# A change to a kernel

A Trainium2 kernel in raw Bass. Each change is traced through the code before it is run; then its result is given, and at the end why.

## The inputs

From the reference program:

~~~python
D_MODEL = 1024
BATCH = 1
SEQ = 512
DEPTH = 2
CHUNK = 64
N_MIXERS = 2
N_MLSTM = (DEPTH + 1) // 2
N_DIFF = DEPTH // 2
M_HEADS = 4
M_DK = D_MODEL // M_HEADS
M_DV = D_MODEL // M_HEADS
M_CONV = 4
M_IN_COLS = 2 * M_HEADS * M_DK + 2 * M_HEADS * M_DV + 2 * M_HEADS
D_HEADS = 8
D_HD = D_MODEL // (2 * D_HEADS)
D_VD = 2 * D_HD
D_IN_COLS = 3 * D_HEADS * D_VD
Q_BLOCK = 128
REL_BUCKETS = 32
REL_MAX_DIST = 128
D_FF = 2816
FFN_CONV = 3
LN_EPS = 1e-5
DEEPNORM_ALPHA = (2.0 * DEPTH) ** 0.25
DEEPNORM_BETA = (8.0 * DEPTH) ** -0.25
CTX_LEN = 256
GRID_W = 64
HEAD_DIM = 64
N_HEADS = D_MODEL // HEAD_DIM
CONV_CH = D_MODEL // 2
FOURIER_CH = D_MODEL // 2
FOURIER_GROUP = 64
CONV_WIDTH = 3
WIN_ROWS = 8
WIN_COLS = 16
D_FF_2 = 4 * D_MODEL
N_MOD = 6
EPS = 1e-6
_drawn_inputs = setup_inputs
def setup_inputs(seed=0):
    out = dict(first_inputs(seed))
    for name, value in second_inputs(seed + 1).items():
        if name != "x":
            out[name + "_2"] = value
    return out
def setup_inputs(seed=0):
    import zlib
    import numpy as np
    out = dict(_drawn_inputs(seed))
    spreads = {}
    factors = {'m_conv_b': 8.0,
     'm_norm_g': 8.0,
     'd_norm_g': 8.0,
     'f_conv_b': 5.436,
     'ctx_2': 24.464,
     'norm_mix_g_2': 5.683,
     'norm_mlp_g_2': 37.688,
     'na_q_g_2': 200.0,
     'na_k_g_2': 200.0,
     'na_rpb_2': 200.0,
     'c_ctx_2': 8.0,
     'na_w_qkv_2': 8.0,
     'na_w_out_2': 8.0}
    for name, (base, spread) in spreads.items():
        noise = np.random.default_rng([zlib.crc32(name.encode()), seed]).standard_normal(out[name].shape)
        drawn = base * np.exp(spread * noise) if base else spread * noise
        out[name] = __import__('jax').numpy.asarray(drawn.astype(out[name].dtype))
    for name, factor in factors.items():
        out[name] = (out[name] * factor).astype(out[name].dtype)
    return out
~~~

## The kernel

This version passes the check below. Parts that the changes do not touch are left out, as marked.

~~~python
from contextlib import ExitStack
import numpy as np
import concourse.bass as bass
from concourse import mybir
F32 = mybir.dt.float32
F32R = mybir.dt.float32r
ALU = mybir.AluOpType
ACT = mybir.ActivationFunctionType
AX = mybir.AxisListType.X
ds = bass.ds
P = 128
D = 1024
KT = D // P
T = 512
C = 256
TC = T + C
HALF_TC = TC // 2
# ... lines 18 to 22 left out
MH, DK = 4, 256
# ... lines 24 to 38 left out
def plan():
    phases, j0, kinds, adas = [], 0, {}, [16]
    def add(kind, n, layer, src, fill, nk=KT, ctx=False, ada=None, **more):
# ... lines 42 to 47 left out
        if ada is not None:
# ... lines 49 to 69 left out
    def mlp(layer, u_fill, h_fill, ctx, ada=None):
# ... lines 71 to 87 left out
    at, n = {}, 0
# ... lines 89 to 92 left out
        at[name] = (n, n + width)
# ... lines 94 to 105 left out
    def link(self, instruction):
        instruction.then_inc(self.semaphore, 1)
        self.count += 1
        self.engine.wait_ge(self.semaphore, self.offset + self.count)
# ... lines 110 to 115 left out
    if not (isinstance(value, int) and value <= 0):
        engine.wait_ge(semaphore, value)
def is_first(i):
    return isinstance(i, int) and i == 0
def rounds(engine, n, body, peel=False, steps=None, per=0):
    first = 0
    if peel:
        if steps:
            steps.enter(0, per)
        body(0)
        if steps:
            steps.leave(1)
        first = 1
    if n > first:
        with engine.Fori(first, n) as i:
            if steps:
                steps.enter(i - first if first else i, per)
            body(i)
            if steps:
                steps.leave(n - first)
def build(nc, a, out):
    with ExitStack() as stack:
        sem_made = {}
        def S(name):
            if name not in sem_made:
                sem_made[name] = stack.enter_context(nc.semaphore(name))
            return sem_made[name]
        KB = 1024
        base = (nc.sbuf_base + 511) // 512 * 512
        A_X = base
        A_CT = A_X + 16 * KB
# ... lines 147 to 153 stand in the diff
        A_C = A_T + 6 * KB
        def at(name, shape, offset, dtype=F32):
            return nc.alloc_sbuf_tensor_at(name, [P] + shape, dtype, offset=offset)
        XT = at("XT", [KT, T], A_X)
        CT = at("CT", [KT, C], A_CT)
        Hh = at("Hh", [KT, TC], A_B, F32R)
# ... lines 160 to 167 stand in the diff
        CSQ = at("CSQ", [C], A_U + 4 * KB)
        WH = at("WH", [4, KT, P], A_W, F32R)
        WL = at("WL", [4, KT, P], A_W + 16 * KB, F32R)
        RAW = at("RAW", [2, KT, P], A_RAW)
        ADA = at("ADA", [2, D], A_ADA)
        ADA0 = at("ADA0", [8, D], A_B + 16 * KB)
        RAW0 = [RAW[:, 0], RAW[:, 1]] + [ADA[:, u].rearrange("p (k n) -> p k n", k=KT) for u in range(2)]
        CB = at("CB", [2, D], A_CT)
        CB2 = at("CB2", [2, D], A_Y)
        AJ = at("AJ", [D], A_Y + 8 * KB)
        TT = at("TT", [2, TC], A_T)
        SB = [at("SB0", [TC], A_B + 21 * KB), at("SB1", [TC], A_B + 45 * KB)]
        UF = at("UF", [KT, TC], A_Y)
        SQ = at("SQ", [KT, T], A_U + 32 * KB)
        OH = at("OH", [KT, T], A_B, F32R)
        OL = at("OL", [KT, T], A_B + 16 * KB, F32R)
        o = A_C
        IDENT = at("IDENT", [P], o); o += 512
        MEAN = at("MEAN", [P], o); o += 512
        HALF = at("HALF", [P], o); o += 512
        TRI = at("TRI", [P], o); o += 512
        PRM = at("PRM", [NPRM], o); o += (4 * NPRM + 31) // 32 * 32
        MOD = at("MOD", [NADA, 2], o); o += 8 * NADA
        AD = at("AD", [4, 2], o); o += 32
        G2 = at("G2", [KT, 2], o); o += 64
        B2 = at("B2", [KT, 2], o); o += 64
        GATE = at("GATE", [KT, 2], o); o += 64
        COLS = at("COLS", [32], o); BSUM = at("BSUM", [2, 2], o); o += 128
        FLOOR = at("FLOOR", [16], o); o += 64
        SS = at("SS", [32], o); o += 128
        RSC = at("RSC", [32], o); BHL = at("BHL", [KT, 2, 2], o, F32R); o += 128
# ... lines 199 to 202 left out
        VX = at("VX", [4, MH, DK + 2], A_B + 32 * KB)
# ... lines 204 to 210 left out
        HN = at("HN", [4, D], A_U)
        WT = at("WT", [4, T], A_U + 40 * KB)
        PT = at("PT", [2, 4, T], A_U + 24 * KB)
        QD = at("QD", [16, T], A_B)
        VD = at("VD", [4, D], A_B + 32 * KB)
        STRIP = at("STRIP", [2, T], A_Y)
        DLAM = at("DLAM", [4 * DHD], A_Y + 4 * KB)
        DTMP = at("DTMP", [4 * DHD], A_Y + 5 * KB)
        PD = at("PD", [2, T], A_Y + 6 * KB)
        OD = at("OD", [2, 4, P], A_Y + 10 * KB)
        DSQ = at("DSQ", [P], A_Y + 14 * KB)
        ZD = at("ZD", [3, 2, T], A_U + 32 * KB)
        PTD = at("PTD", [2, T], A_U + 44 * KB)
        AXT = at("AXT", [TC], A_T)
        PRODW = T + C + 3
        APR = at("APR", [PRODW], A_Y + 12 * KB)
        ACV = at("ACV", [PRODW], A_Y + 16 * KB)
        FTT = at("FTT", [T // 2 + C // 2], A_Y)
        FP = at("FP", [TC], A_Y + 3 * KB)
        FG = at("FG", [6, 2 * P], A_Y + 6 * KB)
        YF = at("YF", [TC], A_Y + 20 * KB)
        FOD = at("FOD", [2, P], A_Y + 23 * KB)
        OH2 = at("OH2", [KT, TC], A_B, F32R)
        OL2 = at("OL2", [KT, TC], A_B + 24 * KB, F32R)
        DCS = at("DCS", [2 * P], A_ADA)
        DX = at("DX", [6, 2, P], A_ADA + KB)
        QN = at("QN", [KT, T], A_CT)
        QNl = at("QNl", [KT, T], A_CT, F32R)
        OHN = at("OHN", [KT, T], A_CT, F32R)
        VN = at("VN", [9, D], A_B + 8 * KB)
        KN = at("KN", [KT, TC], A_B + 44 * KB)
        KNl = at("KNl", [KT * TC + C], A_B + 44 * KB, F32R)
        OLN = at("OLN", [KT, TC], A_B + 44 * KB, F32R)
        NSQ = at("NSQ", [TC], A_B + 68 * KB)
        NRS = at("NRS", [2, TC], A_ADA)
        KNh = at("KNh", [2 * TC + C], A_T, F32R)
        QNh = at("QNh", [2, T], A_U, F32R)
        ZP = at("ZP", [3, 2, T], A_U + 4 * KB)
# ... lines 249 to 256 stand in the diff
        BANK += [stack.enter_context(nc.psum_tensor(f"bank{b}", [P, T], F32)) for b in range(4, 8)]
        def banks_of(p):
            if p["kind"] == "res" and p["layer"] == 1:
                return (0, 1, 2, 3)
            if p["layer"] == 3 and not p["ctx"] and p["kind"] != "na_v":
                return (0, 1, 2, 3)
            return (0, 1, 4, 7) if p["layer"] < 2 else (0, 1)
        FOURIER = ((BANK[4], BANK[5]), (BANK[6], BANK[7]))
        def turned_group(n, c):
            w = 2 * P if n else 4 * P
            return FOURIER[n][c][:, 0:w].rearrange("p (b q n) -> p b q n", q=2, n=64)
        def group_of(n, c):
            return FG[:, 4 * n:4 + 2 * n].rearrange("p b (q c n) -> p b q c n", q=2, c=2)[:, :, :, c]
        VT_BANKS = (((5, 6, 3, 0), (1, 4, 7, 2)), ((0, 1, 4, 5), (6, 7, 2, 3)))
        D_BACK = (2, 3, 2, 3, 2, 3, 4, 5)
        NA_S = ((6, 7), (0, 1))
        def nv_bank(engine, half, b):
            if b < 5:
                engine.wait_ge(S("nv_bank"), 5 * half + b + 1)
            else:
                engine.wait_ge(S("pe_job"), N_V + 4 * half + 4)
        def nv_tile(half, b):
            return VN[:, NA_VTILES.index(b * P) if b < 4 else 3 + b, half * T:(half + 1) * T]
        def two(ap):
            return ap.rearrange("p (a n) -> p a n", a=2)[:, :, 0:C]
        def na_keys(t, b):
            return slice(t * TC, t * TC + 2 * (C + NA_KEY0[b]))
        def bank_of(p, u):
            b = banks_of(p)
            return BANK[b[u % len(b)]]
        def pair_of(p, u):
            return PAIR[u % 2]
        def read_of(p, u):
            if p["ctx"]:
                return pair_of(p, u)[:, P:P + T], pair_of(p, u)[:, P + T:P + TC]
# ... lines 292 to 300 left out
        def brings_ada(p, i):
            return p["ada"] is not None and (p["ada"] not in ADA_GROUPS or p["groups"][0] <= i < p["groups"][1])
# ... lines 303 to 355 left out
        def _(sp):
# ... lines 357 to 388 left out
            for dst, name in ((IDENT, "ident"), (MEAN, "mean"), (HALF, "half"), (TRI, "tri")):
                sp.dma_start(dst[:], a[name]).then_inc(S("const_land"), 16)
            pending = None
            for n, p in enumerate(phases):
                def body(i, p=p, ada_before=None):
                    for u in range(4):
                        if not (p["j0"] == 0 and is_first(i)):
                            load_raw(i * 4 + (p["j0"] + u), u % 2)
                        if ada_before is not None:
# ... lines 398 to 408 left out
            if pending is not None:
# ... lines 410 to 429 left out
        def context_pool(pool, k, tiles):
            def gain(t):
                pool.wait_ge(S("c_mul"), 8 * k + t + 1)
                u = UF[:, t, T:TC]
                pool.tensor_scalar(u, u, G2[:, t, 1:2], B2[:, t, 1:2], ALU.mult, ALU.add).then_inc(S("c_normed"), 1)
# ... lines 435 to 441 left out
        def normed_low(pool, fill):
            for t in range(KT):
                pool.wait_ge(S("uf_done"), 8 * fill + t + 1)
                pool.tensor_tensor(U1l[:, t], UF[:, t, 0:T], U1h[:, t].bitcast(F32), ALU.subtract).then_inc(S("u_ready"), 1)
        @block.gpsimd
        def _(pool):
            def lo(j, s4, s2):
                pool.wait_ge(S("hi_done"), j + 1)
                pool.tensor_tensor(WL[:, s4], RAW[:, s2], WH[:, s4].bitcast(F32), ALU.subtract)\
# ... lines 451 to 480 left out
            def neighbourhood_pool():
                def low(t):
                    pool.wait_ge(S("n_hi"), t + 1)
                    pool.tensor_tensor(QNl[:, t], QN[:, t], QNh[:, t % 2].bitcast(F32), ALU.subtract)
                    pool.tensor_tensor(KNl[:, t * TC:(t + 1) * TC], KN[:, t], KNh[:, t % 2 * TC:(t % 2 + 1) * TC].bitcast(F32),
                                       ALU.subtract).then_inc(S("n_lo"), 1)
                def out_low(t):
                    pool.wait_ge(S("o_hi"), 16 + t + 1)
                    pool.tensor_tensor(OLN[:, t, 0:T], OF[:, t % 2], OHN[:, t].bitcast(F32), ALU.subtract).then_inc(S("o_ready"), 1)
                pool.wait_ge(S("pe_job"), N_V + 5)
                pool.memset(NB[:, 0:C], 0.0).then_inc(S("n_zero"), 1)
                low(0)
                low(1)
                for t in range(KT):
                    if t + 2 < KT:
                        low(t + 2)
                    out_low(t)
            before = None
            for n, p in enumerate(phases):
# ... lines 500 to 509 left out
                idx = ends_in_ln(before) if before is not None else None
                if idx is not None and idx != 3:
# ... lines 512 to 528 left out
                behind_ln = idx is not None and idx != 3
# ... lines 530 to 551 left out
        def ffn_lo(dve, tile, pair, half):
            dve.wait_ge(S("h_hi"), pair + 1)
            dve.tensor_tensor(flat(Hl[:, ds(tile, 1), 0:T]), TA2[:, half], flat(Hh[:, ds(tile, 1), 0:T]).bitcast(F32),
                              ALU.subtract).then_inc(S("h_ready"), 1)
# ... lines 556 to 576 left out
        def load_bias(act, t):
            o = C * (1 + t % 2 * 6)
            act.dma_start(NB[:, o:o + 6 * C], a["nbias"][t]).then_inc(S(f"nb_land{t % 2}"), 16)
# ... lines 580 to 634 left out
        def neighbourhood_act(act):
# ... lines 636 to 648 left out
            for i in range(NA_N):
# ... lines 650 to 655 left out
                act.activation(flat(PTN[:, i % 2]), JUNK[:], ACT.Copy).then_inc(S("n_pt"), 1)
# ... lines 657 to 664 left out
        def after_act(act, p, ln_act, rms_act, steps):
            what = norm_after(p)
            is_last = p is phases[-1]
            if what is None:
# ... lines 669 to 676 left out
        def _(act):
# ... lines 678 to 682 left out
            def diff_act(residual):
# ... lines 684 to 688 left out
                def copy_job(j, dst, scale=1.0):
                    act.wait_ge(S("pe_job"), j + 1)
                    act.activation(dst, BANK[j % 2][:], ACT.Copy, scale=scale).then_inc(S("bank_read"), 1)
# ... lines 692 to 757 left out
            def opening_tile(t):
                act.wait_ge(S(f"ada_begin{(2 * t + 1) % 8}"), 32 * (t // 4 + 1))
                act.wait_ge(S("g2_done"), t + 1)
                act.activation(U1h[:, t], XT[:, t], ACT.Identity, bias=B2[:, t, 0:1], scale=G2[:, t, 0:1]).then_inc(S("u_hi"), 1)
                act.activation(UF[:, t, 0:T], XT[:, t], ACT.Identity, bias=B2[:, t, 0:1], scale=G2[:, t, 0:1])\
# ... lines 763 to 780 left out
            def ln_act(p, idx):
# ... lines 782 to 788 left out
                for t in range(KT):
# ... lines 790 to 793 left out
                    else:
                        act.activation(U1h[:, t], XT[:, t], ACT.Identity, bias=B2[:, t, 0:1], scale=G2[:, t, 0:1])\
                            .then_inc(S("u_hi"), 1)
                        act.activation(UF[:, t, 0:T], XT[:, t], ACT.Identity, bias=B2[:, t, 0:1], scale=G2[:, t, 0:1])\
                            .then_inc(S("uf_done"), 1)
            def context_hi(k, t):
                act.wait_ge(S("c_normed"), 8 * k + t + 1)
                act.activation(Uh[:, t, T:TC], UF[:, t, T:TC], ACT.Copy).then_inc(S("uc_hi"), 1)
            def rms_act(k, p, ctx):
# ... lines 803 to 811 left out
                for t in range(KT):
# ... lines 813 to 817 left out
                    act.activation(Uh[:, t, 0:T], UF[:, t, 0:T], ACT.Identity, bias=B2[:, t, 0:1]).then_inc(S("u_hi"), 1)
# ... lines 819 to 836 left out
            def epilogue(i, p, u):
                bank_out(i, p, u)
                if ends_in_ln(p) is not None:
                    shifted_squares(ends_in_ln(p), i, u)
            def bank_out(i, p, u):
# ... lines 842 to 856 left out
                elif kind == "vt":
                    if u == 3:
# ... lines 859 to 861 left out
                        for b in range(4):
                            src, dst = BANK[VT_BANKS[p["layer"]][i][b]][:], VD[:, b, i * T:(i + 1) * T]
                            if p["layer"] == 0:
                                src, dst = src.rearrange("p (h n) -> p h n", h=2), VX[:, b, 2 * i:2 * i + 2, 0:DK]
                            act.activation(dst, src, ACT.Copy).then_inc(S("bank_read"), 1)
# ... lines 867 to 878 left out
                elif kind == "mlp_up":
# ... lines 880 to 883 left out
                    ins = act.activation(TT[:, u % 2, 0:T], SB[u][:, 0:T] if early else bank[:], ACT.Relu,
                                         bias=BSUM[:, u, 0:1] if early else 0.0)
                    if p["ctx"]:
                        ins = act.activation(TT[:, u % 2, T:TC], SB[u][:, T:TC] if early else cbank, ACT.Relu,
                                             bias=BSUM[:, u, 1:2] if early else 0.0)
# ... lines 889 to 894 left out
                elif kind == "res2" or (kind == "down" and p["last"] and p["layer"] == 2):
# ... lines 896 to 907 left out
                    ins = act.activation(token_view(k, Uh[:, jl, 0:T]), input_view(k, XT[:, jl]), ACT.Copy, scale=G2[:, jl, 0:1])
                    if k == 1:
                        ins = act.activation(Uh[:, jl, T:TC], CT[:, jl], ACT.Copy, scale=G2[:, jl, 1:2])
# ... lines 911 to 940 left out
                elif kind in ("na_q", "na_k"):
# ... lines 942 to 944 left out
                    if kind == "na_q" and is_first(i) and u < early_jobs(p):
                        act.wait_ge(S("early_done"), 3)
                        ins = act.activation(QN[:, u], bank[:], ACT.Identity, bias=BSUM[:, u, 0:1])
# ... lines 948 to 955 left out
            for n, p in enumerate(phases):
# ... lines 957 to 971 left out
                if first(p, "ab", 2):
                    for dst, name in ((DCS, "dcs"), (DX, "dx")):
                        act.dma_start(dst[:], a[name]).then_inc(S("table_land"), 16)
# ... lines 975 to 1026 left out
                if p is phases[-1]:
                    rounds(act, n_rounds - 1, body)
                    body(n_rounds - 1)
                elif p["kind"] in ("vt", "na_v") or norm_after(p) is not None and not first(p, "res", 1):
# ... lines 1031 to 1106 left out
        def values_pe(pe, p):
            for j in range(8):
# ... lines 1109 to 1115 left out
                for kk in range(2):
# ... lines 1117 to 1119 left out
                    for b in range(4):
                        for w in (WH, WL):
                            pe.matmul(BANK[banks[b]][:], U1h[:, k, b * P:(b + 1) * P], flat(w[:, i, 4 * kk:4 * kk + 4]),
                                      start=k == 0 and w is WH, stop=False)
# ... lines 1124 to 1267 left out
        def na_values_pe(pe, p, head_norm):
            for j in range(8):
                half, i = divmod(j, 4)
                pe.wait_ge(S("lo_done"), N_V + j + 1)
                for g, (kk, b) in enumerate([(kk, b) for kk in range(2) for b in ((0, 2, 5, 4, 1, 3) if j else (0, 1, 5, 4, 2, 3))]
# ... lines 1273 to 1288 left out
                    for m, (x, w) in enumerate(((Uh, WH), (Ul, WH), (Uh, WL))):
# ... lines 1290 to 1294 left out
        def neighbourhood_pe(pe):
# ... lines 1296 to 1305 left out
            def av(i):
# ... lines 1307 to 1317 left out
                for s, tile in enumerate((7, 8, v0, v1)):
                    for c in range(2):
                        mm = pe.matmul(BANK[4][64 * c:64 * c + 64, b * P:(b + 1) * P],
                                       VN[:, tile, (2 * t + c) * NHD:(2 * t + c + 1) * NHD],
                                       PTN[:, i % 2, c, s * P:(s + 1) * P], start=s == 0, stop=s == 3)
# ... lines 1323 to 1344 left out
        def _(pe):
# ... lines 1346 to 1397 left out
            def halves(p, u):
                if p["ctx"]:
                    return pair_of(p, u)[:, P:T], pair_of(p, u)[:, T:T + HALF_TC]
                return bank_of(p, u)[:], None
            def side_by_side(p):
                xh, xl = (U1h, U1l) if p["layer"] < 2 else (Uh, Ul)
# ... lines 1404 to 1407 left out
                w0 = HALF_TC if p["ctx"] else T
                def first_half(k):
                    pe.wait_ge(S("u_hi"), p["fill"] + k + 1)
                    for u in jobs:
                        for w in (WH, WL):
                            pe.matmul(halves(p, u)[0], w[:, u, k], xh[:, k, 0:w0], start=k == 0 and w is WH, stop=False)
                    pe.wait_ge(S("u_ready"), p["fill"] + k + 1)
                    for u in jobs:
                        mm = pe.matmul(halves(p, u)[0], WH[:, u, k], xl[:, k, 0:w0], start=False, stop=k == KT - 1)
                        if k == KT - 1 and not p["ctx"]:
                            mm.then_inc(S("pe_job"), 1)
                def second_half(k, us):
                    pe.wait_ge(S("uc_ready"), p["fill"] - 32 + k + 1)
                    for u in us:
                        for m, (w, x) in enumerate(((WH, xh), (WH, xl), (WL, xh))):
                            mm = pe.matmul(halves(p, u)[1], w[:, u, k], x[:, k, HALF_TC:TC], start=k == 0 and m == 0,
# ... lines 1424 to 1442 left out
            def products(p, u, k):
                xh, xl = {"u": (U1h, U1l) if p["layer"] < 2 else (Uh, Ul), "h": (Hh, Hl),
                          "o": {2: (OH2, OL2), 3: (OHN, OLN)}.get(p["layer"], (OH, OL))}[p["src"]]
                st, en = k == inner(p)[0], k == inner(p)[-1]
                for m, (w, x) in enumerate(((WH, xh), (WH, xl), (WL, xh))):
                    if p["ctx"]:
                        for dst, c in zip(halves(p, u), (0, HALF_TC)):
                            mm = pe.matmul(dst, w[:, u, k], x[:, k, c:c + HALF_TC], start=st and m == 0, stop=en and m == 2)
                    else:
                        mm = pe.matmul(bank_of(p, u)[:], w[:, u, k], x[:, k, 0:T], start=st and m == 0, stop=en and m == 2)
# ... lines 1453 to 1473 left out
            def stream(i, p):
# ... lines 1475 to 1484 left out
                for u in range(begun, 4):
# ... lines 1486 to 1490 left out
                    for k in inner(p):
                        if k == 5 and p["kind"] == "na_k" and not (u == 0 and is_first(i)):
                            head_norm_pe(i, p, u - 1)
                        if begun and idx is not None and k == 2 and u == 2 and LN_SHIFT[idx] == 1:
# ... lines 1495 to 1498 left out
                        if k == inner(p)[-1] and idx is not None and 4 * i + u == 7:
                            ln_sums(idx)
                        elif k == inner(p)[-1] and norm_after(p) is not None and 4 * i + u == 7:
# ... lines 1502 to 1510 left out
                    if idx is not None and 4 * i + u == LN_SHIFT[idx]:
# ... lines 1512 to 1564 left out
            def products_for_the_clock(n):
                for _ in range(n):
                    pe.matmul(BANK[6][:, 0:P], MEAN[:], IDENT[:], start=True, stop=True)
            def ln_sums(idx):
                by_token, rest = (BANK[b] for b in LN_BANKS[idx][2:])
                pe.wait_ge(S("z_seven"), idx + 1)
                token_sums(BANK[1], ZS[:, 0:T], True, False)
                pe.wait_ge(S("sq_add"), 6 * idx + 6)
                token_sums(by_token, SQ[:, 0], True, False)
                pe.matmul(rest[:], MEAN[:], ZS[:, 0:T], start=True, stop=False)
                if idx == 3:
                    pe.wait_ge(S("dve_squares"), 1)
                    context_sums(BANK[3], CSQ[:], True, True).then_inc(S("cs_sum"), 1)
            def ln_pe(idx):
                by_token, rest = (BANK[b] for b in LN_BANKS[idx][2:])
                products_for_the_clock(4)
                pe.wait_ge(S("shifted"), 8 * idx + 8)
                token_sums(BANK[1], XT[:, 7], False, True).then_inc(S("d_sum"), 1)
                pe.wait_ge(S("squared"), 8 * idx + 8)
                token_sums(by_token, SQ[:, 7], False, True).then_inc(S("var_sum"), 1)
                pe.matmul(rest[:], MEAN[:], XT[:, 7], start=False, stop=True).then_inc(S("mean_sum"), 1)
                widen_tokens(idx + 1)
                products_for_the_clock(7)
            def rms_sums(k, ctx):
                pe.wait_ge(S("x_sum"), 8 * k - 1)
                token_sums(BANK[5], TT[:, 0, 0:T], True, False)
                if ctx:
                    pe.wait_ge(S("c_sum"), 8 * k - 1)
                    context_sums(BANK[7], TT[:, 0, T:TC], True, False)
            def early_tile(k, p, u, t):
                pe.wait_ge(S("gained"), 8 * (k - 1) + t + 1)
# ... lines 1596 to 1614 stand in the diff
                    for t in tiles:
                        if t == 0:
                            pe.wait_ge(S("lo_done"), p["j0"] + u + 1)
                            pe.wait_ge(S("bank_read"), p["j0"] - 1 + u if p["ctx"] else p["j0"] - 3)
                        early_tile(k, p, u, t)
                def last_sums():
                    pe.wait_ge(S("x_sq"), 8 * k)
                    token_sums(BANK[5], TT[:, 1, 0:T], False, True).then_inc(S("ms_sum"), 1)
                    if ctx:
                        pe.wait_ge(S("c_sq"), 8 * k)
                        context_sums(BANK[7], TT[:, 1, T:TC], False, True).then_inc(S("cs_sum"), 1)
                if early_jobs(p) == 2:
                    begin(0, range(2))
                    last_sums()
                    begin(1, range(1))
                    widen_tokens(5 + k)
                    begin(1, range(1, 2))
                    widen_context(k)
                    for t in range(2, 6):
# ... lines 1634 to 1642 stand in the diff
                    begin(0, range(3, 5))
                    widen_tokens(5 + k)
                    begin(0, range(5, 6))
# ... lines 1646 to 1652 stand in the diff
                    pe.wait_ge(S("const_land"), 16 * 4)
                if first(p, "res", 0):
                    mlstm_pe(pe)
                if p["kind"] == "vt":
                    values_pe(pe, p)
                    continue
                if p["kind"] == "qkd":
                    diff_pe(pe)
                    continue
                if p["kind"] == "na_v":
                    na_values_pe(pe, p, head_norm_pe)
                    continue
                if first(p, "res2", 3):
                    neighbourhood_pe(pe)
                if p["j0"] == 0:
                    rounds(pe, p["n"] // 4 - 1, lambda i, p=p: stream(i + 1, p))
                elif p["kind"] == "gate_o":
                    stream(0, p)
                    pe.wait_ge(S("bank_read"), 24)
                    pe.wait_ge(S("gate_rows"), 1)
                    for q in range(2):
                        for b in range(4):
                            mm = pe.transpose(BANK[2][:, 16 * q + 4 * b:16 * q + 4 * b + 4], GM[0:4, 1 + q, b * P:(b + 1) * P],
                                              IDENT[0:4, 0:4])
                    mm.then_inc(S("gate_cols_pe"), 1)
                    pe.wait_ge(S("table_land"), 16)
                    mlstm_gates_pe(pe, 0)
                    stream(1, p)
                elif first(p, "res", 1):
                    stream(1, p)
                elif first(p, "res", 0):
                    mixer_output(p)
                    stream(1, p)
                elif norm_after(p) is not None:
# ... lines 1687 to 1694 left out
                if what and what[0] == "ln":
                    ln_pe(what[1])
                    if what[1] == 3 and p is not phases[-1]:
# ... lines 1698 to 1714 left out
                elif what and p is not phases[-1]:
                    rms_pe(what[1], what[2], phases[n + 1])
        @block.vector
        def _(dve):
# ... lines 1719 to 1744 left out
            def ln_gains(layer, vec, idx):
# ... lines 1746 to 1748 left out
                link(dve.tensor_tensor(B2[:, :, 0:1], G2[:, :, 1:2], b, ALU.mult))
                link(dve.tensor_tensor(B2[:, :, 0:1], B2[:, :, 0:1], mod(layer, vec), ALU.add))
                link(dve.tensor_tensor(G2[:, :, 0:1], G2[:, :, 1:2], g, ALU.mult))
            def rms_gains(layer, vec, idx):
# ... lines 1753 to 1759 left out
                link(dve.tensor_copy(B2[:, :, 0:n], mod(layer, vec, 0, n)))
            dve.wait_ge(S("prm_land"), 16)
            dve.wait_ge(S("cb_ready"), 1)
            def opening_lo(t):
                dve.wait_ge(S("uf_done"), t + 1)
                dve.tensor_tensor(U1l[:, t], UF[:, t, 0:T], U1h[:, t].bitcast(F32), ALU.subtract).then_inc(S("u_ready"), 1)
            def opening_sums(k):
# ... lines 1767 to 1774 left out
                dve.tensor_tensor(B2[:, k, 0:1], AD[:, q, 0:1], prm("bada", 2 * k), ALU.add)
                dve.scalar_tensor_tensor(out=G2[:, k, 0:1], in0=AD[:, q + 1, 0:1], scalar=1.0, in1=prm("bada", 2 * (KT + k)),
                                         op0=ALU.add, op1=ALU.add).then_inc(S("g2_done"), 1)
            def opening_weight_lo(j):
                dve.wait_ge(S("hi_done"), j + 1)
                dve.tensor_tensor(WL[:, j], RAW0[j], WH[:, j].bitcast(F32), ALU.subtract).then_inc(S("lo_done"), 1)
# ... lines 1781 to 1792 left out
            dve.tensor_tensor(GWl[:], GW[:], GWh[:].bitcast(F32), ALU.subtract).then_inc(S("gate_lo"), 1)
# ... lines 1794 to 1803 left out
            def gate_rows_dve():
# ... lines 1805 to 1812 left out
                link(dve.tensor_tensor(GR[0:4, 6], GR[0:4, 4], GR[0:4, 3], ALU.subtract))
                link(dve.tensor_tensor_scan(GR[0:4, 7], GR[0:4, 6], GR[0:4, 6], 0.0, ALU.add, ALU.bypass))
                link(dve.tensor_tensor(GM[0:4, 1], GR[0:4, 0], GR[0:4, 7], ALU.subtract))
# ... lines 1816 to 1819 left out
            def conv(dst, bank, taps, weight, bias, begun=False):
                if not begun:
                    link(dve.tensor_scalar(dst, bank[:], weight(taps - 1), bias, ALU.mult, ALU.add))
                for back in range(1, taps):
                    ins = dve.scalar_tensor_tensor(out=dst[:, back:T], in0=bank[:, 0:T - back], scalar=weight(taps - 1 - back),
                                                   in1=dst[:, back:T], op0=ALU.mult, op1=ALU.add)
# ... lines 1826 to 1879 left out
            def residual(i, p, u, bank, cbank):
                jl, j = i * 4 + u, i * 4 + (p["j0"] + u)
                idx = ends_in_ln(p)
                if idx is not None and (idx, jl) != (0, 7):
# ... lines 1884 to 1892 left out
                if idx is not None and jl == 7:
# ... lines 1894 to 1914 left out
            def epilogue(i, p, u):
# ... lines 1916 to 1939 left out
                elif kind == "mlp_up":
# ... lines 1941 to 1943 left out
                    ins = dve.scalar_tensor_tensor(out=TT[:, u % 2, 0:T], in0=SB[u][:, 0:T] if early else bank[:],
                                                   scalar=BSUM[:, u, 0:1] if early else 0.0, in1=TT[:, u % 2, 0:T], op0=op, op1=ALU.mult)
                    if p["ctx"]:
                        ins = dve.scalar_tensor_tensor(out=TT[:, u % 2, T:TC], in0=SB[u][:, T:TC] if early else cbank,
                                                       scalar=BSUM[:, u, 1:2] if early else 0.0, in1=TT[:, u % 2, T:TC], op0=op, op1=ALU.mult)
                    ins.then_inc(S("early_done" if early else "bank_read"), 1)
                    dve.wait_ge(S("h_hi2"), jj + 1)
                    dve.tensor_tensor(flat(Hl[:, ds(jl, 1), 0:w]), TT[:, u % 2, 0:w], flat(Hh[:, ds(jl, 1), 0:w]).bitcast(F32),
                                      ALU.subtract).then_inc(S("h_ready"), 1)
# ... lines 1953 to 1960 left out
                elif kind == "ab":
                    if u == 0:
                        dve.wait_ge(S("f_copy"), i + 1)
                        at_least(dve, S("f_first"), 2 * i)
                        for out, x, upper in ((FP[:, 0:T], bank[:, 0:T // 2], FTT[:, 0:T // 2]),
# ... lines 1966 to 1969 left out
                            for q, op in enumerate((ALU.add, ALU.subtract)):
# ... lines 1971 to 1980 left out
                    elif u == 2:
# ... lines 1982 to 1995 left out
                        for q, op in enumerate((ALU.add, ALU.subtract)):
# ... lines 1997 to 1999 left out
                        dve.tensor_tensor(flat(OL2[:, ds(4 + i, 1)]), YF[:], flat(OH2[:, ds(4 + i, 1)]).bitcast(F32), ALU.subtract)\
                            .then_inc(S("o_ready"), 1)
                    elif u == 3:
# ... lines 2003 to 2007 left out
                        link(dve.tensor_tensor(flat(OL2[:, ds(i, 1), 0:T]), ACV[:, 1:1 + T],
                                               flat(OH2[:, ds(i, 1), 0:T]).bitcast(F32), ALU.subtract))
                        link(dve.tensor_tensor(flat(OL2[:, ds(i, 1), T:TC]), ACV[:, T + 2:T + 2 + C],
                                               flat(OH2[:, ds(i, 1), T:TC]).bitcast(F32), ALU.subtract))
# ... lines 2012 to 2038 left out
            def na_logits(i):
# ... lines 2040 to 2047 left out
                for c in range(2):
                    o = 2 * C * (1 + t % 2 * 6 + 3 * c + NA_MASK[b])
                    m = 2 * (i % 3) + c
                    dve.tensor_tensor_reduce(two(ZP[:, i % 3, c]), two(BANK[NA_S[i % 2][c]][:]), two(NB[:, 0:o]), -1.0, 3.0e38,
# ... lines 2052 to 2064 left out
            def ln(p, idx, nxt):
# ... lines 2066 to 2074 left out
                link(dve.tensor_tensor(SM[:, 48:52], one_of_each(by_token), SM[:, 44:48], ALU.subtract))
                dve.tensor_scalar(SM[:, 48:52], SM[:, 48:52], 0.0, None, ALU.max).then_inc(S("var_ready"), 1)
                def centre(t):
                    dve.tensor_tensor(XT[:, t], XT[:, t], rest[:], ALU.subtract).then_inc(S("centred"), 1)
                dve.wait_ge(S("token_root"), idx + 1)
                dve.reciprocal(SM[:, 56:60], SM[:, 48:52]).then_inc(S("token_scale"), 1)
                dve.wait_ge(S("mean_sum"), 2 * idx + 2)
                centre(0)
                dve.wait_ge(S("scale_wide"), idx + 1)
                for t in range(KT):
                    dve.wait_ge(S("centred"), 8 * idx + t + 1)
                    dve.tensor_tensor(XT[:, t], XT[:, t], BANK[2][:], ALU.mult).then_inc(S("normed"), 1)
                    for n in (1, 2) if t == 0 else (t + 2,):
                        if n < KT:
                            centre(n)
                if idx == 3:
                    dve.wait_ge(S("mean_sum"), 9)
                    dve.tensor_copy(SQ[:, 1], BANK[1][:]).then_inc(S("var_ready"), 1)
            def token_scale(n, ctx=False):
                dve.wait_ge(S("token_root"), n)
                dve.reciprocal(SM[:, 56:60], SM[:, 48:52]).then_inc(S("token_scale"), 1)
                if ctx:
                    dve.wait_ge(S("ctx_root"), n - 4)
                    dve.reciprocal(SM[:, 60:62], SM[:, 52:54]).then_inc(S("ctx_scale"), 1)
                dve.wait_ge(S("scale_wide"), n)
            RMS_OF = ((2, 0, 0), (2, 3, 2), (3, 0, 1), (3, 3, 3))
            def gained_low(p, jl):
                k = norm_after(p)[1]
                dve.wait_ge(S("gained_hi"), 8 * (k - 1) + jl + 1)
                u = token_view(k, Uh[:, jl, 0:T]).bitcast(F32)
                ins = dve.scalar_tensor_tensor(out=token_view(k, Ul[:, jl, 0:T]), in0=input_view(k, XT[:, jl]), scalar=G2[:, jl, 0:1],
                                               in1=u, op0=ALU.mult, op1=ALU.subtract)
                if k == 1:
                    ins = dve.scalar_tensor_tensor(out=Ul[:, jl, T:TC], in0=CT[:, jl], scalar=G2[:, jl, 1:2],
                                                   in1=Uh[:, jl, T:TC].bitcast(F32), op0=ALU.mult, op1=ALU.subtract)
                ins.then_inc(S("gained"), 1)
# ... lines 2111 to 2118 stand in the diff
                ins = dve.tensor_tensor(SB[u][:, 0:T], bank[:], TT[:, 0, 0:T], ALU.mult)
                if p["ctx"]:
                    dve.wait_ge(S("ctx_out"), k + 1)
                    ins = dve.tensor_tensor(SB[u][:, T:TC], cbank, TT[:, 1, 0:C], ALU.mult)
                ins.then_inc(S("bank_read"), 1)
            def rms(k, p, ctx):
                def low(t):
                    dve.wait_ge(S("u_hi"), 8 * (4 + k) + t + 1)
                    dve.scalar_tensor_tensor(out=Ul[:, t, 0:T], in0=UF[:, t, 0:T], scalar=B2[:, t, 0:1],
                                             in1=Uh[:, t, 0:T].bitcast(F32), op0=ALU.add, op1=ALU.subtract).then_inc(S("u_ready"), 1)
                def context_low(t):
                    dve.wait_ge(S("uc_hi"), 8 * k + t + 1)
                    dve.tensor_tensor(Ul[:, t, T:TC], UF[:, t, T:TC], Uh[:, t, T:TC].bitcast(F32), ALU.subtract)\
                        .then_inc(S("uc_ready"), 1)
                behind = 2 if k else 3
                if k == 0:
                    rms_gains(*RMS_OF[k])
                token_scale(5 + k, ctx)
                if k:
                    dve.sem_inc(S("x_sum"), 1)
                    if ctx:
                        dve.sem_inc(S("c_sum"), 1)
                for t in range(KT):
                    if k == 0:
                        dve.wait_ge(S("x_done"), 8 * 3 + t + 1)
                    u, x, scale = UF[:, t, 0:T], XT[:, t], BANK[4][:]
                    if k == 2:
                        u = u.rearrange("p (w r) -> p r w", r=ROWS)
                        x, scale = (v.rearrange("p (r w) -> p r w", r=ROWS) for v in (x, scale))
                    dve.scalar_tensor_tensor(out=u, in0=x, scalar=G2[:, t, 0:1], in1=scale, op0=ALU.mult, op1=ALU.mult)\
                        .then_inc(S("rms_normed"), 1)
                    if t >= 1:
                        low(t - 1)
# ... lines 2152 to 2159 left out
                low(KT - 1)
# ... lines 2161 to 2165 left out
            def mlstm_dve():
# ... lines 2167 to 2178 left out
                def mixed_lo(t):
                    dve.wait_ge(S("o_hi"), t + 1)
                    dve.tensor_tensor(OL[:, t], OS[:, t], OH[:, t].bitcast(F32), ALU.subtract).then_inc(S("o_ready"), 1)
                for h in range(MH):
                    dve.wait_ge(S("m_mb"), h + 1)
                    for s in range(4):
                        dve.tensor_scalar(WT[:, s, 0:T - P * s], BANK[6 + h % 2][:, P * s:T], COLS[:, 4 * s + h:4 * s + h + 1], 0.0,
                                          ALU.subtract, ALU.max).then_inc(S("m_arg"), 1)
# ... lines 2187 to 2207 left out
            def diff_dve():
# ... lines 2209 to 2212 left out
                dve.tensor_reduce(SM[:, 0:2], DTMP[:, 0:128].rearrange("p (q n) -> p q n", q=2), AX, ALU.add).then_inc(S("lam_sums"), 1)
                link(dve.tensor_scalar(SM[:, 32:40], PRM[:, COL["dnorm_g"][0]:COL["dnorm_g"][1]], 1.0 - LAMBDA_INIT, None, ALU.mult))
                def lambda_of():
                    dve.wait_ge(S("lam_exp"), 1)
                    link(dve.tensor_tensor(SM[:, 4:5], SM[:, 3:4], SM[:, 2:3], ALU.subtract))
# ... lines 2218 to 2257 left out
                def head_lo(h):
                    dve.wait_ge(S("o_hi"), 8 + h + 1)
                    dve.tensor_tensor(OL[:, h], TT[:, h % 2, 0:T], OH[:, h].bitcast(F32), ALU.subtract).then_inc(S("o_ready"), 1)
# ... lines 2261 to 2293 left out
                for i in range(NA_N):
                    t, b = divmod(i, 4)
                    if i + 2 < NA_N:
                        na_logits(i + 2)
                    if b == 0 and t >= 1:
                        out_of(t - 1)
                    if b == 2 and t + 2 < KT:
                        head_hi(t + 2)
                    if b == 3:
                        roots(t)
                out_of(KT - 1)
            for n, p in enumerate(phases):
                if first(p, "res", 0):
                    mlstm_dve()
                if p["kind"] == "qkd":
                    diff_dve()
                    continue
                if first(p, "vt", 0):
                    gate_rows_dve()
                if p["kind"] == "na_k":
                    link(dve.tensor_scalar(SM[:, 40:41], prm("qg"), NHD ** -0.5, None, ALU.mult))
                if first(p, "ab", 2):
                    dve.wait_ge(S("uc_ready"), 8)
                    link(dve.memset(APR[:], 0.0))
                if first(p, "res2", 3):
                    neighbourhood_dve()
                if p["j0"] and p["kind"] in ("qk", "up", "mlp_up", "down", "res", "res2"):
                    dve.wait_ge(S("bank_read"), p["j0"])
                if "gates" in p:
                    before_res(p)
                if norm_after(p) is not None and ends_in_ln(p) is None:
# ... lines 2325 to 2332 stand in the diff
                        behind = p["kind"] == "qk"
                        if first(p, "res", 0) and (i, u) == (1, 3):
                            before_tile(0, 7)
                        if brings_ada(p, i) and not behind:
                            ada_job(i - p["groups"][0], p["ada"], u)
                        epilogue(i, p, u)
                        if first(p, "res", 1) and (i, u) == (0, 1):
                            dve.wait_ge(S("hi_done"), D_RES + 5)
                            dve.tensor_tensor(WL[:, 0], RAW[:, 0], WH[:, 0].bitcast(F32), ALU.subtract).then_inc(S("lo_done"), 1)
                        if brings_ada(p, i) and behind:
                            ada_job(i - p["groups"][0], p["ada"], u)
                    if brings_ada(p, i):
                        ada_out(i - p["groups"][0], p["ada"])
                if p["ada"] in (96, 144):
                    dve.wait_ge(S("cb_ready"), 3 if p["ada"] == 96 else 5)
                if p["kind"] == "gate_o":
                    body(0)
                    dve.wait_ge(S("gate_cols_pe"), 1)
                    dve.tensor_copy(COLS[:], BANK[2][:, 0:32]).then_inc(S("gate_cols"), 1)
                    body(1)
                    continue
                if p["kind"] == "na_v":
                    body(0)
                    body(1)
                    continue
                if norm_after(p) is not None or p["ada"] in ADA_GROUPS or p["kind"] == "ab":
                    for i in range(p["n"] // 4):
                        body(i)
                else:
                    rounds(dve, p["n"] // 4, body, peel=peeled(p) or p["kind"] == "up" or early_jobs(p) > 0, steps=steps, per=links(p))
                if p["kind"] == "up":
# ... lines 2364 to 2367 left out
                is_last = p is phases[-1]
# ... lines 2369 to 2385 left out
def wide_jobs(w):
    halves = w.reshape(KT // 2, 2, P, 2, T).transpose(3, 0, 2, 1, 4)
    return halves.reshape(KT, P, KT, P)
# ... lines 2389 to 2393 left out
def layout(i):
# ... lines 2395 to 2400 left out
    st = [jobs(m_in[:, :2 * D], every, range(16)), wide_jobs(m_in[:, 2 * D:3 * D]),
          jobs(m_in[:, 3 * D:4 * D], every, range(KT)), jobs(i["m_w_out"][0], every, range(KT))]
    def ffn(l):
        for g in range(3):
            tiles = list(range(8 * g, min(8 * g + 8, FT)))
            st.append(jobs(i["f_w_up"][l], every, [c for t in tiles for c in (t, FT + t)]))
            st.append(jobs(i["f_w_down"][l], tiles, range(KT)))
    def mlp(l):
        for g in range(MLP_GROUPS):
            st.append(jobs(i["mlp_w1_2"][l], every, range(8 * g, 8 * g + 8)))
            st.append(jobs(i["mlp_w2_2"][l], list(range(8 * g, 8 * g + 8)), range(KT)))
    ffn(0)
    d_in = i["d_w_in"][0]
    st += [wide_jobs(d_in[:, 2 * D:]), jobs(d_in, every, [c for h in range(DH) for c in (h, DH + h)]),
           jobs(i["d_w_out"][0], every, range(KT))]
    ffn(1)
    st += [jobs(i["ab_w_in_2"][0], every, [c for t in range(4) for c in (12 + t, t, 4 + t, 8 + t)]),
           jobs(i["ab_w_out_2"][0], every, range(KT))]
    mlp(0)
    st += [jobs(i["na_w_qkv_2"][0], every, range(16)), wide_jobs(i["na_w_qkv_2"][0][:, 2 * D:]),
           jobs(i["na_w_out_2"][0], every, range(KT))]
    mlp(1)
    a["wst"] = np.concatenate(st)
# ... lines 2424 to 2497 left out
~~~

## The check

Each version is built for the chip and then run in the instruction-level simulator with its race detector on. The run must end, and the outputs must be finite and agree with the reference within bounds. A version can fail by a data race, a semaphore race, a deadlock, NaN or inf, wrong values, a read of memory that it has not written, or a refusal by the build. The simulator fills memory that was never written with NaN and refuses most reads of bytes that still belong to an earlier tile.

## Change 1, to the kernel above

~~~diff
--- before.py
+++ after.py
@@ -147,7 +147,7 @@
         A_B = A_CT + 8 * KB
         A_Y = A_B + 48 * KB
         A_U = A_Y + 24 * KB
-        A_W = A_U + 48 * KB
+        A_W = A_U + 48 * KB + 128
         A_RAW = A_W + 32 * KB
         A_ADA = A_RAW + 8 * KB
         A_T = A_ADA + 8 * KB
@@ -160,8 +160,9 @@
         Hl = at("Hl", [KT, TC], A_B + 24 * KB, F32R)
         TG = at("TG", [2, T], A_Y + 16 * KB)
         TA2 = at("TA2", [2, T], A_Y + 20 * KB)
-        Uh = at("Uh", [KT, TC], A_U, F32R)
-        Ul = at("Ul", [KT, TC], A_U + 24 * KB, F32R)
+        UB = at("UB", [KT, TC + 4], A_U, F32R)
+        Uh = UB[:, :, 0:TC]
+        Ul = at("Ul", [KT, TC], A_U + 24 * KB + 128, F32R)
         U1h = at("U1h", [KT, T], A_U, F32R)
         U1l = at("U1l", [KT, T], A_U + 16 * KB, F32R)
         ZS = at("ZS", [TC], A_U)
@@ -249,8 +250,8 @@
         OF = at("OF", [2, T], A_U + 16 * KB)
         RB = at("RB", [8, 64], A_U + 20 * KB)
         RX = at("RX", [T], A_U + 22 * KB)
-        NB = at("NB", [24 * 256], A_U + 24 * KB)
-        PTN = at("PTN", [2, 2, T], A_U + 37 * KB)
+        NB = at("NB", [24 * 256], A_U + 24 * KB + 128)
+        PTN = at("PTN", [2, 2, T], A_U + 37 * KB + 128)
         PAIR = [stack.enter_context(nc.psum_tensor(f"pair{b}", [P, 2 * T], F32)) for b in range(2)]
         JUNK = PAIR[1]
         BANK = [PAIR[b // 2][:, b % 2 * T:(b % 2 + 1) * T] for b in range(4)]
@@ -1596,19 +1597,21 @@
                 for m, (w, x) in enumerate(((WH, Uh), (WH, Ul), (WL, Uh))):
                     st, en = t == 0 and m == 0, t == KT - 1 and m == 2
                     if p["ctx"]:
-                        for dst, c in zip(halves(p, u), (0, HALF_TC)):
-                            mm = pe.matmul(dst, w[:, u, t], x[:, t, c:c + HALF_TC], start=st, stop=en)
+                        pe.matmul(halves(p, u)[0], w[:, u, t], x[:, t, 0:HALF_TC], start=st, stop=en)
+                        if x is Uh:
+                            mm = pe.matmul(pair_of(p, u)[:, T:T + HALF_TC + 4], w[:, u, t], UB[:, t, HALF_TC:TC + 4], start=st, stop=en)
+                        else:
+                            mm = pe.matmul(halves(p, u)[1], w[:, u, t], x[:, t, HALF_TC:TC], start=st, stop=en)
                     else:
                         mm = pe.matmul(bank_of(p, u)[:], w[:, u, t], x[:, t, 0:T], start=st, stop=en)
                 if t == KT - 1:
                     mm.then_inc(S("pe_job"), 1)
                 elif u == early_jobs(p) - 1:
                     mm.then_inc(S("gained_used"), 1)
-            def shift_sums(p, u):
-                n = 4 if p["ctx"] else 2
+            def shift_sums(u):
                 for t in range(KT):
                     for w in (WH, WL):
-                        pe.matmul(BANK[5 + u][:, 0:n], w[:, u, t], BHL[:, t].rearrange("p a b -> p (a b)")[:, 0:n],
+                        pe.matmul(BANK[5 + u][:, 0:2], w[:, u, t], BHL[:, t].rearrange("p a b -> p (a b)")[:, 0:2],
                                   start=t == 0 and w is WH, stop=t == KT - 1 and w is WL)
             def rms_pe(k, ctx, p):
                 def begin(u, tiles):
@@ -1634,9 +1637,8 @@
                         for u in range(2):
                             early_tile(k, p, u, t)
                     for u in range(2):
-                        early_tile(k, p, u, KT - 2)
-                        shift_sums(p, u)
-                        early_tile(k, p, u, KT - 1)
+                        for t in (KT - 2, KT - 1):
+                            early_tile(k, p, u, t)
                 else:
                     begin(0, range(3))
                     last_sums()
@@ -1646,7 +1648,7 @@
                     if ctx:
                         widen_context(k)
                     begin(0, range(6, KT - 1))
-                    shift_sums(p, 0)
+                    shift_sums(0)
                     begin(0, range(KT - 1, KT))
             for n, p in enumerate(phases):
                 if first(p, "vt", 0):
@@ -2111,8 +2113,8 @@
             def early_scaled(k, p, u):
                 dve.wait_ge(S("pe_job"), p["j0"] + u + 1)
                 bank, cbank = read_of(p, u)
-                link(dve.tensor_reduce(BSUM[:, u, 0:2 if p["ctx"] else 1],
-                                       BANK[5 + u][:, 0:4 if p["ctx"] else 2].rearrange("p (w h) -> p w h", h=2), AX, ALU.add))
+                shifts = pair_of(p, u)[:, T + HALF_TC:T + HALF_TC + 4] if p["ctx"] else BANK[5 + u][:, 0:2]
+                link(dve.tensor_reduce(BSUM[:, u, 0:2 if p["ctx"] else 1], shifts.rearrange("p (w h) -> p w h", h=2), AX, ALU.add))
                 if k == 2:
                     dve.tensor_tensor(by_column(bank[:]), by_column(bank[:]), in_grid(TT[:, 0, 0:T]), ALU.mult).then_inc(S("early_done"), 1)
                     return
@@ -2325,8 +2327,9 @@
                     if p is not phases[-1]:
                         k = norm_after(p)[1]
                         rms_gains(*RMS_OF[k])
-                        link(dve.tensor_copy(BHL[:, :, :, 0], B2[:]))
-                        link(dve.tensor_tensor(BHL[:, :, :, 1], B2[:], BHL[:, :, :, 0].bitcast(F32), ALU.subtract))
+                        high, low = ((UB[:, :, TC + h:TC + 4:2] if k == 1 else BHL[:, :, :, h]) for h in range(2))
+                        link(dve.tensor_copy(high, B2[:]))
+                        link(dve.tensor_tensor(low, B2[:], high.bitcast(F32), ALU.subtract))
                     link(dve.memset(TT[:, 0], 0.0))
                 def body(i, p=p):
                     for u in range(4):
~~~

### Trace

1. Hunks in order.
 - `A_W` moves up 128 bytes, and with it A_RAW, A_ADA, A_T, A_C.
 - `Uh` becomes a view of the new `UB` [KT, TC + 4]; `Ul` moves up 128 bytes.
 - `NB` and `PTN` move up 128 bytes.
 - `early_tile`, ctx case: the second-half product with Uh is 388 columns wide, into `pair_of(p, u)[:, T:T + HALF_TC + 4]`.
 - `shift_sums` loses its ctx form and its call in the two-job branch; the one-job branch keeps it on BANK[5].
 - `early_scaled` reduces pair columns 896 to 899 when ctx.
 - The B2 high and low parts go into UB for k == 1, else into BHL.

2. Bytes. A UB row is 772 * 4 = 3088; eight make 24704 = 24 KB + 128. Ul starts at exactly A_U + 24704 and ends at A_U + 48 KB + 128, the new A_W. NB holds 24 * 256 * 4 = 24 KB and ends there too. `load_bias` fills at most to column 256 * 13, which is 13 KB past NB's start; PTN begins 13 KB past it and ends 8 KB later. The relative layout of NB, PTN and Ul is unchanged. Total growth is 128 bytes; NPRM, NADA and the tail of the constants are left out, so no total can be formed.

3. Does Uh's new pitch create an overlap with a buffer that was safe before? Tile t now starts at 3088t, which is 16t bytes later.
 - ZS, 0 to 3071, covers only tile 0, as before; CSQ, 4096 to 5119, only tile 1.
 - In the neighbourhood phase QNh is 0 to 4095, tiles 0 and 1, as before. ZP slot 0, 4096 to 8191, covers tiles 1 and 2. ZP slot 2, 12288 to 16383, gains the tail of tile 3 (9264 to 12335), but it already covered tiles 4 and 5, read later in `na_values_pe` if its left-out k rises with j.
 - OF covers tiles 5 and 6, RB 6 and 7, RX 7, the same sets. Tile 7 ends at 24688, below NB's 24704. Without NB's shift the pool's `memset(NB[:, 0:C], 0.0)` behind N_V + 5 would have reached tile 7 early; with the shift it does not.
 - Ul against SQ: SQ[:, 1] is 34816 to 36863; Ul tile 3 was 33792 to 36863 and is now 33920 to 36991, still containing all of it.
 
 No earlier release appears.

4. Is Uh still usable as written? Printed uses are `Uh[:, t, T:TC]`, `Uh[:, jl, 0:T]`, bitcasts, and one-tile slices in matmuls. Each is contiguous within a tile row. BANK entries are also slices that are sliced again. `x is Uh` compares against the same Python object in the tuple, so m = 0 and 2 take the wide form and m = 1 the narrow one. Left-out uses cannot be checked.

5. Column order. `UB[:, :, TC + h:TC + 4:2]` gives 768, 770 for h = 0 and 769, 771 for h = 1. Shape is [P, 8, 2], matching `B2[:]`. Column 768 + 2w + h therefore holds part h of side w. In PSUM, moving column j of 384:772 lands at 512 + (j - 384), so 768 lands at 896. `shifts` is 896:900, rearranged "(w h)" and summed over h: BSUM[u, 0] for tokens, BSUM[u, 1] for context. The axes agree.

6. The arithmetic. Old sums were (WH + WL) times both parts over all k. Now m = 0 contributes WH times both, m = 2 WL times both, and the narrow m = 1 adds nothing to them. The same four terms result.

7. PSUM flags, job u = 0. At t = 0, m = 0 start is true for 388 columns at the start of bank 1, inside the 512-column limit. The PSUM page says start clears bits over the whole bank and overwrites its output. m = 1 has no start and adds to 384 columns; m = 2 adds to 388. A middle trip, t = 3, adds throughout. At t = 7, m = 2 is last and wide, so `mm` is that matmul and `pe_job` rises upon its completion. The first half lies in bank 0, a separate zero region. u = 1 uses banks 2 and 3 likewise. No second group opens in these banks.

8. Who writes UB columns 768 to 771 before PE reads them? DVE, before the body of the phase with k == 1: `link(dve.tensor_copy(high, B2[:]))`, then the linked subtract. Each link makes DVE wait for completion. `gained_low` comes later on DVE and raises `gained`; `early_tile` waits for `gained` >= t + 1 at k = 1. The read is behind both writes at t = 0 and every later t. Is k consistent between writer and reader? The wide read needs p["ctx"] on the next phase; k == 1 is the only k for which `gained_low` forms a context part. For k = 2, `early_scaled` returns with the token part only, and k = 3 reads BHL provided its up phase lacks ctx. That phase's definition is left out, but `banks_of` and the old ctx split fit it.

9. Could the two-job branch run without ctx, losing its sums? It calls `widen_context(k)` unguarded, while the other branch has `if ctx:`. The two-job branch is the context case, and its shift sums now come from the pair. The one-job branch calls `shift_sums(0)` with two columns, and the reduction reads BANK[5][:, 0:2]. Both routes have a producer.

10. Does anything overwrite the pad between write and read? ACT's early writes are `Uh[:, jl, 0:T]` and `[T:TC]`; `context_hi` stops at TC. Printed buffers at A_U used by LN or attention belong to other phases. The ab-phase matmuls stop at TC, and the previous readers of those bytes are older layers already consumed by DVE's path.

11. Bank hand-over. The reduction of 896:900 waits for `pe_job` and is linked before `bank_read` rises, so the pair is not refilled under it. PE meanwhile writes u = 1's other pair. Before the first wide write, PE waits for `bank_read` >= j0 - 1 + u. Removing the BANK[5] and BANK[6] sums removes no increment. Link counts stay at one in the reduction and two in the B2 writes.

12. Operand legality. Both parts are written with F32R outputs, as BHL was; the DVE operand is one PSUM tensor, fp32, 4-byte aligned. `high.bitcast(F32)` keeps element size. N = 388 is even and contiguous.

13. Weighing. The riskiest new access is PE's read of `UB[:, t, HALF_TC:TC + 4]`, closed by the `gained` wait behind the linked DVE writes. Residual risk is the 128 bytes of space and left-out users of Uh. The forecast is that the version passes.

Verdict before the run: it passes the check (chance of passing: 85 in 100).

### Result

The version passed the check.

## Why change 1 passed

A near version read memory that it had not written, or went out of bounds:

~~~text
RuntimeError: Attempt to read data for sbuf tensor UB_55 (id: 12) accessed memory that's potentially conflicting with
  - NB_143 (line 156, 
~~~

From that version to this one:

~~~diff
--- before.py
+++ after.py
@@ -251,6 +251,6 @@
         RB = at("RB", [8, 64], A_U + 20 * KB)
         RX = at("RX", [T], A_U + 22 * KB)
-        NB = at("NB", [24 * 256], A_U + 24 * KB)
-        PTN = at("PTN", [2, 2, T], A_U + 37 * KB)
+        NB = at("NB", [24 * 256], A_U + 24 * KB + 128)
+        PTN = at("PTN", [2, 2, T], A_U + 37 * KB + 128)
         PAIR = [stack.enter_context(nc.psum_tensor(f"pair{b}", [P, 2 * T], F32)) for b in range(2)]
         JUNK = PAIR[1]
~~~

The riskiest place is the byte range just past `Uh`. `UB` has rows of TC + 4 = 772 words, 3088 bytes. Its eight rows end at A_U + 24704, which is 128 bytes past A_U + 24 KB.

The near version left `NB` at `A_U + 24 * KB`. Its first 32 words then lay on columns 740 to 771 of `UB` row 7, and columns 740 to 767 of those are live context values of `Uh`. The pool clears `NB[:, 0:C]` once `pe_job` reaches `N_V + 5`, while jobs of the second half of `na_values_pe` remain. The message names a read of `UB` conflicting with `NB`. Likely this was PE's read of row 7 after that memset; the message names no instruction.

`NB = at("NB", [24 * 256], A_U + 24 * KB + 128)` keeps them apart. `NB` again begins exactly where `Ul` does, as in the earlier kernel, where `Uh` ended at exactly A_U + 24 KB. The memset therefore covers only `Ul` row 0, columns 0 to 255, the same bytes its wait already guarded. `PTN` moves along, staying 13 KB past `NB`, and the new `A_W` leaves room for both `NB` and `Ul`, which end at A_U + 49280. The rule that live bytes must not be shared comes from the code's layout and the message.

On a chip. No chip run of this version is shown, and a pass in the simulator leaves that open.

The trace in hindsight. The forecast was right, and step 3 decided it: it named the pool's memset and said that without `NB`'s shift it "would have reached tile 7 early", which the near version's run bears out. Step 2 gave the byte sums behind it. Steps that rested on left-out lines: step 2 on the space total, step 3 on the order of k in `na_values_pe`, step 4 on unseen uses of `Uh`, steps 8 and 9 on which phases have ctx and two early jobs, step 10 on earlier users of the pad. The pass settles these for the simulator: the constants fit and no unseen use of `Uh` broke.

To carry over. When a buffer placed at a fixed offset gets longer rows, recompute its end in bytes and check every alias that began at its old end, above all one written while the buffer's last row is still to be read.
